# A change to a kernel

A Trainium2 kernel in Tile. Each change is traced through the code before it is run; then its result is given, and at the end why.

## The reference

~~~python
import jax, jax.numpy as jnp
from jax import lax
import numpy as np
D_MODEL = 2048
BATCH = 1
SEQ = 256
DEPTH = 1
N_HEADS = 16
HEAD_DIM = 128
D_LIN = N_HEADS * HEAD_DIM
CONV_QKV = 4
CHUNK = 64
POOL_WINDOWS = (2, 4, 8, 16)
N_POOL_GROUPS = len(POOL_WINDOWS)
D_POOL = D_MODEL
POOL_GROUP_DIM = D_POOL // N_POOL_GROUPS
D_FF = 5632
CONV_FFN = 3
EPS = 1e-6
D_IN_PROJ = 4 * D_LIN + 2 * N_HEADS + D_POOL + 2 * D_MODEL
kernel_name = "hybrid_gdn_pool_convglu_trunk"
def rmsnorm(x, w):
    xf = x.astype(jnp.float32)
    y = xf * lax.rsqrt(jnp.mean(xf * xf, axis=-1, keepdims=True) + EPS)
    return (y * w.astype(jnp.float32)).astype(x.dtype)
def l2norm(x):
    xf = x.astype(jnp.float32)
    return xf * lax.rsqrt(jnp.sum(xf * xf, axis=-1, keepdims=True) + EPS)
def causal_dwconv(x, w):
    width = w.shape[0]
    seq = x.shape[1]
    xp = jnp.pad(x, ((0, 0), (width - 1, 0), (0, 0)))
    y = xp[:, 0:seq] * w[0]
    for j in range(1, width):
        y = y + xp[:, j:j + seq] * w[j]
    return y
def gated_delta_rule(q, k, v, g, beta):
    f32 = jnp.float32
    q, k, v, g, beta = (t.astype(f32) for t in (q, k, v, g, beta))
    bsz, seq, nh, dk = q.shape
    dv = v.shape[-1]
    pad = (-seq) % CHUNK
    if pad:
        q, k, v = (jnp.pad(t, ((0, 0), (0, pad), (0, 0), (0, 0))) for t in (q, k, v))
        g, beta = (jnp.pad(t, ((0, 0), (0, pad), (0, 0))) for t in (g, beta))
    n_chunks = (seq + pad) // CHUNK
    def to_chunks(t):
        return t.reshape(bsz, n_chunks, CHUNK, nh, t.shape[-1]).transpose(0, 3, 1, 2, 4)
    q, k, v = to_chunks(q), to_chunks(k), to_chunks(v)
    g = g.reshape(bsz, n_chunks, CHUNK, nh).transpose(0, 3, 1, 2)
    beta = beta.reshape(bsz, n_chunks, CHUNK, nh).transpose(0, 3, 1, 2)
    g = jnp.cumsum(g, axis=-1)
    tril = jnp.tril(jnp.ones((CHUNK, CHUNK), dtype=bool))
    strict = jnp.tril(jnp.ones((CHUNK, CHUNK), dtype=bool), k=-1)
    diff = g[..., :, None] - g[..., None, :]
    decay = jnp.exp(jnp.where(tril, diff, -jnp.inf))
    k_beta = k * beta[..., None]
    v_beta = v * beta[..., None]
    lmat = jnp.where(strict, jnp.einsum('bhnid,bhnjd->bhnij', k_beta, k) * decay, 0.0)
    amat = lmat + jnp.eye(CHUNK, dtype=f32)
    rhs = jnp.concatenate([v_beta, k_beta * jnp.exp(g)[..., None]], axis=-1)
    sol = lax.linalg.triangular_solve(amat, rhs, left_side=True, lower=True, unit_diagonal=True)
    u_val = sol[..., :dv]
    w_cum = sol[..., dv:]
    attn_intra = jnp.einsum('bhnid,bhnjd->bhnij', q, k) * decay
    q_decay = q * jnp.exp(g)[..., None]
    k_to_end = k * jnp.exp(g[..., -1:] - g)[..., None]
    chunk_decay = jnp.exp(g[..., -1])
    xs = tuple(jnp.moveaxis(t, 2, 0) for t in (u_val, w_cum, q_decay, attn_intra, k_to_end, chunk_decay))
    def step(state, inp):
        u_c, w_c, qd_c, at_c, ke_c, dec_c = inp
        v_new = u_c - jnp.einsum('bhcd,bhdv->bhcv', w_c, state)
        o_c = jnp.einsum('bhcd,bhdv->bhcv', qd_c, state) + jnp.einsum('bhij,bhjv->bhiv', at_c, v_new)
        state = state * dec_c[..., None, None] + jnp.einsum('bhcd,bhcv->bhdv', ke_c, v_new)
        return state, o_c
    state0 = jnp.zeros((bsz, nh, dk, dv), dtype=f32)
    _, o = lax.scan(step, state0, xs)
    o = o.transpose(1, 0, 3, 2, 4).reshape(bsz, n_chunks * CHUNK, nh, dv)
    return o[:, :seq]
def causal_multiscale_pool(u):
    seq = u.shape[1]
    uf = u.astype(jnp.float32)
    cs = jnp.pad(jnp.cumsum(uf, axis=1), ((0, 0), (1, 0), (0, 0), (0, 0)))
    t = jnp.arange(seq)
    outs = []
    for gi, win in enumerate(POOL_WINDOWS):
        hi = cs[:, 1:, gi]
        lo = cs[:, jnp.maximum(t + 1 - win, 0), gi]
        cnt = jnp.minimum(t + 1, win).astype(jnp.float32)
        outs.append((hi - lo) / cnt[None, :, None])
    pooled = jnp.stack(outs, axis=2)
    return (pooled - uf).astype(u.dtype)
def setup_inputs(seed: int = 0) -> dict:
    key = jax.random.key(seed)
    ks = jax.random.split(key, 20)
    f32 = jnp.float32
    def nrm(k, shape, scale):
        return jax.random.normal(k, shape, f32) * scale
    def gain(k, shape):
        return 1.0 + 0.02 * jax.random.normal(k, shape, f32)
    x = jax.random.normal(ks[0], (BATCH, SEQ, D_MODEL), f32)
    a_init = jax.random.uniform(ks[4], (DEPTH, N_HEADS), f32, 1.0, 16.0)
    dt = jnp.exp(jax.random.uniform(ks[5], (DEPTH, N_HEADS), f32, np.log(1e-3), np.log(1e-1)))
    dt_bias = dt + jnp.log(-jnp.expm1(-dt))
    return {
        "x": x,
        "norm_mix_w": gain(ks[1], (DEPTH, D_MODEL)),
        "w_in": nrm(ks[2], (DEPTH, D_MODEL, D_IN_PROJ), D_MODEL ** -0.5),
        "conv_qkv_w": nrm(ks[3], (DEPTH, CONV_QKV, 3 * D_LIN), CONV_QKV ** -0.5),
        "a_log": jnp.log(a_init),
        "dt_bias": dt_bias,
        "gdn_norm_w": gain(ks[6], (DEPTH, HEAD_DIM)),
        "pool_w": nrm(ks[7], (DEPTH, N_POOL_GROUPS, POOL_GROUP_DIM, POOL_GROUP_DIM), POOL_GROUP_DIM ** -0.5),
        "pool_scale": gain(ks[8], (DEPTH, D_POOL)),
        "w_out": nrm(ks[9], (DEPTH, D_MODEL, D_MODEL), D_MODEL ** -0.5),
        "norm_ffn_w": gain(ks[10], (DEPTH, D_MODEL)),
        "w_up": nrm(ks[11], (DEPTH, D_MODEL, 2 * D_FF), D_MODEL ** -0.5),
        "conv_ffn_w": nrm(ks[12], (DEPTH, CONV_FFN, D_FF), CONV_FFN ** -0.5),
        "conv_ffn_b": nrm(ks[13], (DEPTH, D_FF), 0.02),
        "w_down": nrm(ks[14], (DEPTH, D_FF, D_MODEL), D_FF ** -0.5),
        "norm_final_w": gain(ks[15], (D_MODEL,)),
    }
def reference(x, norm_mix_w, w_in, conv_qkv_w, a_log, dt_bias, gdn_norm_w, pool_w, pool_scale,
              w_out, norm_ffn_w, w_up, conv_ffn_w, conv_ffn_b, w_down, norm_final_w):
    bsz, seq, _ = x.shape
    splits = np.cumsum([D_LIN, D_LIN, D_LIN, D_LIN, N_HEADS, N_HEADS, D_POOL, D_MODEL]).tolist()
    for l in range(DEPTH):
        h = rmsnorm(x, norm_mix_w[l])
        proj = jnp.einsum('bsd,de->bse', h, w_in[l])
        q, k, v, z, b_raw, a_raw, p_in, g_a, g_b = jnp.split(proj, splits, axis=-1)
        qkv = jax.nn.silu(causal_dwconv(jnp.concatenate([q, k, v], axis=-1), conv_qkv_w[l]))
        q, k, v = jnp.split(qkv, 3, axis=-1)
        q = l2norm(q.reshape(bsz, seq, N_HEADS, HEAD_DIM)) * (HEAD_DIM ** -0.5)
        k = l2norm(k.reshape(bsz, seq, N_HEADS, HEAD_DIM))
        v = v.reshape(bsz, seq, N_HEADS, HEAD_DIM)
        beta = jax.nn.sigmoid(b_raw.astype(jnp.float32))
        g_log = -jnp.exp(a_log[l].astype(jnp.float32)) * jax.nn.softplus(
            a_raw.astype(jnp.float32) + dt_bias[l].astype(jnp.float32))
        o = gated_delta_rule(q, k, v, g_log, beta).astype(x.dtype)
        o = rmsnorm(o, gdn_norm_w[l]) * jax.nn.silu(z.reshape(bsz, seq, N_HEADS, HEAD_DIM))
        y_a = o.reshape(bsz, seq, D_LIN)
        pooled = causal_multiscale_pool(p_in.reshape(bsz, seq, N_POOL_GROUPS, POOL_GROUP_DIM))
        y_b = jnp.einsum('bsgc,gcd->bsgd', pooled, pool_w[l]).reshape(bsz, seq, D_POOL) * pool_scale[l]
        mixed = jax.nn.sigmoid(g_a) * y_a + jax.nn.sigmoid(g_b) * y_b
        x = x + jnp.einsum('bsd,de->bse', mixed, w_out[l])
        h = rmsnorm(x, norm_ffn_w[l])
        gate, up = jnp.split(jnp.einsum('bsd,df->bsf', h, w_up[l]), 2, axis=-1)
        gate = causal_dwconv(gate, conv_ffn_w[l]) + conv_ffn_b[l]
        x = x + jnp.einsum('bsf,fd->bsd', jax.nn.gelu(gate, approximate=False) * up, w_down[l])
    return rmsnorm(x, norm_final_w)
_drawn_inputs = setup_inputs
def setup_inputs(seed=0):
    import zlib
    import numpy as np
    out = dict(_drawn_inputs(seed))
    spreads = {}
    factors = {'norm_mix_w': 3.73,
     'gdn_norm_w': 26.761,
     'pool_scale': 22.147,
     'norm_ffn_w': 15.191,
     'conv_ffn_b': 21.378,
     'norm_final_w': 7.545}
    for name, (base, spread) in spreads.items():
        noise = np.random.default_rng([zlib.crc32(name.encode()), seed]).standard_normal(out[name].shape)
        drawn = base * np.exp(spread * noise) if base else spread * noise
        out[name] = __import__('jax').numpy.asarray(drawn.astype(out[name].dtype))
    for name, factor in factors.items():
        out[name] = (out[name] * factor).astype(out[name].dtype)
    return out
~~~

## The kernel

This version passes the check below.

~~~python
from contextlib import ExitStack
import concourse.bass as bass
import concourse.tile as tile
from concourse import bass_utils, mybir
from concourse._compat import with_exitstack
F32 = mybir.dt.float32
F32R = mybir.dt.float32r
I32 = mybir.dt.int32
AF = mybir.ActivationFunctionType
ALU = mybir.AluOpType
P = 128
S = 256
D = 2048
NH = 16
KD = D // P
DFF = 5632
KF = DFF // P
EPS = 1e-6
WINDOWS = (2, 4, 8, 16)
PAD = 16
C_Q, C_K, C_V, C_Z = 0, 2048, 4096, 6144
C_B, C_P, C_GA, C_GB = 8192, 8224, 10272, 12320
B0 = 32
NR = P // B0
AHEAD = 2
WAIT = 5
@with_exitstack
def kernel_body(
    ctx: ExitStack,
    tc: tile.TileContext,
    x: bass.AP,
    norm_mix_w: bass.AP,
    w_in: bass.AP,
    conv_qkv_w: bass.AP,
    a_log: bass.AP,
    dt_bias: bass.AP,
    gdn_norm_w: bass.AP,
    pool_w: bass.AP,
    pool_scale: bass.AP,
    w_out: bass.AP,
    norm_ffn_w: bass.AP,
    w_up: bass.AP,
    conv_ffn_w: bass.AP,
    conv_ffn_b: bass.AP,
    w_down: bass.AP,
    norm_final_w: bass.AP,
    out: bass.AP,
):
    nc = tc.nc
    mm = nc.tensor.matmul
    cpool = ctx.enter_context(tc.tile_pool(name="cpool", bufs=1))
    big = ctx.enter_context(tc.tile_pool(name="big", bufs=1))
    wpool = ctx.enter_context(tc.tile_pool(name="wpool", bufs=3))
    dpool = ctx.enter_context(tc.tile_pool(name="dram", bufs=2, space=bass.MemoryType.DRAM))
    psm = ctx.enter_context(tc.tile_pool(name="psm", bufs=2, space=bass.MemoryType.PSUM))
    psg = ctx.enter_context(tc.tile_pool(name="psg", bufs=4, space=bass.MemoryType.PSUM))
    cnt = [0]
    def nm(s):
        cnt[0] += 1
        return f"{s}_{cnt[0]}"
    def pg(shape=(P, 512)):
        return psg.tile(list(shape), F32, tag="g", name=nm("psg"))
    def cols(w, base, nk):
        return [w[c * 256 : (c + 1) * 256, base : base + 512].rearrange("(k p) f -> p k f", p=P)
                for c in range(nk // 2)]
    srcs = []
    for g in range(4):
        for base in (C_K, C_Q, C_V, C_P, C_GB):
            srcs += cols(w_in[0], base + 512 * g, KD)
            if g == 0 and base == C_K:
                srcs += [w_in[0, c * 1024 : (c + 1) * 1024, C_B : C_B + P].rearrange("(k p) f -> p k f", p=P)
                         for c in range(2)]
        srcs += cols(pool_w[0, g], 0, 4)
        for base in (C_Z, C_GA):
            srcs += cols(w_in[0], base + 512 * g, KD)
    for c in range(4):
        srcs += cols(w_out[0], 512 * c, KD)
    for c in range(DFF // 512):
        srcs += cols(w_up[0], 512 * c, KD) + cols(w_up[0], DFF + 512 * c, KD)
    for c in range(4):
        srcs += cols(w_down[0], 512 * c, KF)
    made = []
    taken = [0]
    def weights():
        begin(taken[0] + AHEAD + 1)
        taken[0] += 1
        return made[taken[0] - 1]
    def begin(n):
        while len(made) < min(len(srcs), n):
            src = srcs[len(made)]
            shape = list(src.shape)
            raw = wpool.tile(shape, F32, tag="raw", name=nm("raw"), bufs=4)
            nc.sync.dma_start(raw, src)
            hi = wpool.tile(shape, F32R, tag="whi", name=nm("whi"))
            nc.scalar.copy(hi, raw)
            lo = wpool.tile(shape, F32R, tag="wlo", name=nm("wlo"))
            nc.vector.tensor_tensor(lo, raw, hi.bitcast(F32), op=ALU.subtract)
            made.append((hi, lo))
    side_work = [iter(())]
    def side():
        next(side_work[0], None)
    def drain():
        for _ in side_work[0]:
            pass
    def gemm_b(rh, rl, nk):
        ps = psm.tile([P, 4, S], F32, tag="m", name=nm("psm"))
        for c in range(nk // 2):
            hi, lo = weights()
            for kk in range(2):
                k = 2 * c + kk
                for f in range(4):
                    w = hi[:, kk, f * P : (f + 1) * P]
                    mm(ps[:, f, :], w, rh(k), start=(k == 0 and f % 2 == 0), stop=False,
                       skip_group_check=True)
                    mm(ps[:, f, :], w, rl(k), start=False, stop=False, skip_group_check=True)
                for f in range(4):
                    mm(ps[:, f, :], lo[:, kk, f * P : (f + 1) * P], rh(k), start=False,
                       stop=(k == nk - 1), skip_group_check=True)
                side()
        return ps
    def gemm_a(lh, ll, nk):
        ps = psm.tile([P, 2, 512], F32, tag="m", name=nm("psm"))
        for c in range(nk // 2):
            hi, lo = weights()
            for kk in range(2):
                k = 2 * c + kk
                for t in range(2):
                    mm(ps[:, t, :], lh(k, t), hi[:, kk, :], start=(k == 0), stop=False)
                    mm(ps[:, t, :], ll(k, t), hi[:, kk, :], start=False, stop=False)
                    mm(ps[:, t, :], lh(k, t), lo[:, kk, :], start=False, stop=(k == nk - 1))
                side()
        return ps
    ones = cpool.tile([P, P], F32, name="ones")
    nc.gpsimd.memset(ones, 1.0)
    ident = cpool.tile([P, P], F32, name="ident")
    nc.gpsimd.affine_select(ident, ones, pattern=[[-1, P]], compare_op=ALU.is_equal, fill=0.0, base=0,
                            channel_multiplier=1)
    epsx = cpool.tile([P, 2], F32, name="epsx")
    nc.gpsimd.memset(epsx, -0.5)
    def mtile(i, shape, dt, name):
        return big.tile(shape, dt, tag=f"m{i}", name=name)
    mix = tc.tile_pool(name="mix", bufs=1)
    mp = mix.__enter__()
    nmrows = mp.tile([KD, P], F32, tag="w1", name="nmrows")
    nc.scalar.dma_start(nmrows, norm_mix_w[0].rearrange("(r p) -> r p", p=P))
    x0 = []
    for c in range(4):
        xc = mtile(c, [P, 2, 512], F32, f"x0_{c}")
        nc.sync.dma_start(xc, x[0, :, c * 512 : (c + 1) * 512].rearrange("(t p) d -> p t d", p=P))
        x0.append(xc)
        begin(c + 1)
    nmw = cpool.tile([P, KD], F32, name="nmw")
    pv = pg()
    nc.tensor.transpose(pv[:, :KD], nmrows, ident[:KD, :KD])
    nc.vector.tensor_copy(nmw, pv[:, :KD])
    xhi = big.tile([P, KD, S], F32R, tag="xhi", name="xhi")
    xlo = big.tile([P, KD, S], F32R, tag="xlo", name="xlo")
    for k2 in range(KD // 2):
        pt = pg([P, 2, S])
        for kk in range(2):
            k = 2 * k2 + kk
            for t in range(2):
                nc.tensor.transpose(pt[:, kk, t * P : (t + 1) * P], x0[k // 4][:, t, (k % 4) * P : (k % 4 + 1) * P],
                                    ident)
        for kk in range(2):
            k = 2 * k2 + kk
            nc.scalar.activation(xhi[:, k, :], pt[:, kk, :], AF.Copy, scale=nmw[:, k : k + 1])
            nc.vector.scalar_tensor_tensor(xlo[:, k, :], pt[:, kk, :], nmw[:, k : k + 1], xhi[:, k, :].bitcast(F32),
                                           op0=ALU.mult, op1=ALU.subtract)
    def xh(k):
        return xhi[:, k, :]
    def xl(k):
        return xlo[:, k, :]
    ps_k0 = gemm_b(xh, xl, KD)
    NV = 16 + 16 + 1 + KF
    V_PS, V_FFN, V_GDN, V_CB = 0, 16, 32, 33
    vrows = mp.tile([NV, P], F32, tag="th", name="vrows")
    for off, n, src in ((V_PS, 16, pool_scale), (V_FFN, 16, norm_ffn_w), (V_GDN, 1, gdn_norm_w), (V_CB, KF, conv_ffn_b)):
        nc.scalar.dma_start(vrows[off : off + n, :], src[0].rearrange("(r p) -> r p", p=P))
    cqrows = mp.tile([96, 2, P], F32, tag="cy", bufs=2, name="cqrows")
    nc.scalar.dma_start(cqrows, conv_qkv_w.rearrange("o j (r p) -> (o j r) p", p=P)
                        .rearrange("(a q) p -> q a p", a=2))
    cfrows = mp.tile([66, 2, P], F32, tag="cy", bufs=2, name="cfrows")
    nc.scalar.dma_start(cfrows, conv_ffn_w.rearrange("o j (r p) -> (o j r) p", p=P)
                        .rearrange("(a q) p -> q a p", a=2))
    alb = cpool.tile([P, NH], F32, name="alb")
    nc.scalar.dma_start(alb, a_log[0].partition_broadcast(P))
    dtb = cpool.tile([P, NH], F32, name="dtb")
    nc.scalar.dma_start(dtb, dt_bias[0].partition_broadcast(P))
    vec = cpool.tile([P, NV], F32, name="vec")
    pv = pg()
    nc.tensor.transpose(pv[:, :NV], vrows, ident[:NV, :NV])
    nc.vector.tensor_copy(vec, pv[:, :NV])
    cqw = cpool.tile([P, 192], F32, name="cqw")
    pv = pg()
    for a in range(2):
        nc.tensor.transpose(pv[:, a * 96 : (a + 1) * 96], cqrows[:, a, :], ident[:96, :96])
    nc.vector.tensor_scalar(cqw, pv[:, :192], 0.5, None, op0=ALU.mult)
    cfw = cpool.tile([P, 132], F32, name="cfw")
    pv = pg()
    for a in range(2):
        nc.tensor.transpose(pv[:, a * 66 : (a + 1) * 66], cfrows[:, a, :], ident[:66, :66])
    nc.vector.tensor_copy(cfw, pv[:, :132])
    psh = cpool.tile([P, 16], F32, name="psh")
    nc.vector.tensor_scalar(psh, vec[:, V_PS : V_PS + 16], 0.5, None, op0=ALU.mult)
    gw4 = cpool.tile([P, 1], F32, name="gw4")
    nc.vector.tensor_scalar(gw4, vec[:, V_GDN : V_GDN + 1], 0.25, None, op0=ALU.mult)
    def rstd_rows(ssq, dst):
        ms = cpool.tile([P, 2], F32, name=nm("ms"))
        nc.vector.tensor_scalar(ms, ssq, 1.0 / D, EPS, op0=ALU.mult, op1=ALU.add)
        rs = cpool.tile([P, 2], F32, name=nm("rs"))
        nc.gpsimd.tensor_tensor(rs, ms, epsx, op=ALU.pow)
        if dst is None:
            return rs
        pr = pg()
        for t in range(2):
            dg = cpool.tile([P, P], F32, tag="diag", bufs=2, name=nm("diag"))
            nc.vector.tensor_scalar(dg, ident, rs[:, t : t + 1], None, op0=ALU.mult)
            mm(pr[:, t * P : (t + 1) * P], ones, dg, start=True, stop=True)
        nc.vector.tensor_copy(dst, pr[:, :S])
        return rs
    ssq4 = cpool.tile([P, 2, 4], F32, tag="ssq4", name="ssq4a")
    for c in range(4):
        for t in range(2):
            junk = cpool.tile([P, 512], F32, tag="sqj", name=nm("junk"))
            nc.scalar.activation(junk, x0[c][:, t, :], AF.Square, accum_out=ssq4[:, t, c : c + 1])
    ssq = cpool.tile([P, 2], F32, name="ssq")
    nc.vector.tensor_reduce(ssq, ssq4, axis=mybir.AxisListType.X, op=ALU.add)
    rb1 = cpool.tile([P, S], F32, tag="rb", name="rb1")
    rstd_rows(ssq, rb1)
    rb4 = rb1.unsqueeze(1).to_broadcast([P, 4, S])
    tri1 = mp.tile([P, 2, P], F32, name="tri1")
    nc.gpsimd.affine_select(tri1[:, 0, :], ones, pattern=[[1, P]], compare_op=ALU.is_ge, fill=0.0, base=0,
                            channel_multiplier=-1)
    nc.gpsimd.tensor_copy(tri1[:, 1, :], ones)
    low = mp.tile([P, P], F32, name="low")
    nc.gpsimd.affine_select(low, ones, pattern=[[-1, P]], compare_op=ALU.is_gt, fill=0.0, base=0,
                            channel_multiplier=1)
    onesr = mp.tile([P, P], F32R, name="onesr")
    nc.vector.tensor_copy(onesr, ones)
    lowr = mp.tile([P, P], F32R, name="lowr")
    nc.vector.tensor_copy(lowr, low)
    def same_block(b, name, tag):
        e = mp.tile([P, P // b, b], F32, tag=tag, name=name)
        o3 = ones.rearrange("p (n b) -> p n b", b=b)
        nc.gpsimd.affine_select(e, o3, pattern=[[-b, P // b], [0, b]], compare_op=ALU.is_ge, fill=0.0,
                                base=0, channel_multiplier=1)
        nc.gpsimd.affine_select(e, e, pattern=[[b, P // b], [0, b]], compare_op=ALU.is_ge, fill=0.0,
                                base=b - 1, channel_multiplier=-1)
        return e
    eb = same_block(B0, "eb", "eb")
    idb = mp.tile([P, 8, B0], F32, name="idb")
    for cq in range(4):
        pr = slice(32 * cq, 32 * cq + 32)
        nc.gpsimd.affine_select(idb[pr], ones[pr, 0:1].unsqueeze(2).to_broadcast([32, 8, B0]),
                                pattern=[[-1, 8], [1, B0]], compare_op=ALU.is_equal, fill=0.0, base=-8 * cq,
                                channel_multiplier=0)
    tio = mp.tile([P, PAD], F32, name="tio")
    nc.gpsimd.iota(tio, pattern=[[1, PAD]], base=1, channel_multiplier=0, allow_small_or_imprecise_dtypes=True)
    icnt = mp.tile([P, 4, PAD], F32, name="icnt")
    for g, w in enumerate(WINDOWS):
        nc.vector.tensor_scalar(icnt[:, g, :], tio, float(w), None, op0=ALU.min)
    nc.vector.reciprocal(icnt, icnt)
    pba = pg([P, S])
    for c in range(2):
        hi, lo = weights()
        for kk in range(8):
            k = 8 * c + kk
            mm(pba, hi[:, kk, :], xhi[:, k, :], start=(k == 0), stop=False)
            mm(pba, hi[:, kk, :], xlo[:, k, :], start=False, stop=False)
            mm(pba, lo[:, kk, :], xhi[:, k, :], start=False, stop=(k == KD - 1))
    bat = mp.tile([32, S], F32, tag="u", name="bat")
    nc.vector.tensor_tensor(bat, pba[:32, :], rb1[:32, :], op=ALU.mult)
    pbt = pg([P, 2, 32])
    for t in range(2):
        nc.tensor.transpose(pbt[:, t, :], bat[:, t * P : (t + 1) * P], ident[:32, :32])
    beta = mp.tile([P, 2, NH], F32, name="beta")
    nc.scalar.activation(beta, pbt[:, :, 0:NH], AF.Tanh, scale=0.5)
    nc.vector.tensor_scalar(beta, beta, 0.5, 0.5, op0=ALU.mult, op1=ALU.add)
    av = mp.tile([P, 2, NH], F32, name="av")
    nc.vector.tensor_tensor(av, pbt[:, :, NH : 2 * NH], dtb.unsqueeze(1).to_broadcast([P, 2, NH]), op=ALU.add)
    na = mp.tile([P, 2, NH], F32, name="na")
    nc.vector.tensor_scalar(na, av, -1.0, None, op0=ALU.mult)
    nc.vector.tensor_tensor(na, na, av, op=ALU.min)
    uu = mp.tile([P, 2, NH], F32, name="uu")
    nc.scalar.activation(uu, na, AF.Exp)
    s1 = mp.tile([P, 2, NH], F32, name="s1")
    nc.vector.tensor_scalar(s1, uu, 2.0, None, op0=ALU.add)
    nc.vector.reciprocal(s1, s1)
    nc.vector.tensor_tensor(s1, s1, uu, op=ALU.mult)
    s2 = mp.tile([P, 2, NH], F32, name="s2")
    nc.vector.tensor_tensor(s2, s1, s1, op=ALU.mult)
    lp = mp.tile([P, 2, NH], F32, name="lp")
    nc.vector.tensor_scalar(lp, s2, 2.0 / 19.0, 2.0 / 17.0, op0=ALU.mult, op1=ALU.add)
    for n in (15, 13, 11, 9, 7, 5, 3, 1):
        nc.vector.tensor_tensor(lp, lp, s2, op=ALU.mult)
        nc.vector.tensor_scalar(lp, lp, 2.0 / n, None, op0=ALU.add)
    nc.vector.tensor_tensor(lp, lp, s1, op=ALU.mult)
    nc.vector.tensor_scalar(av, av, 0.0, None, op0=ALU.max)
    nc.vector.tensor_tensor(lp, lp, av, op=ALU.add)
    ea = mp.tile([P, NH], F32, name="ea")
    nc.scalar.activation(ea, alb, AF.Exp)
    nc.vector.tensor_scalar(ea, ea, -1.0, None, op0=ALU.mult)
    glog = mp.tile([P, 2, NH], F32, name="glog")
    nc.vector.tensor_tensor(glog, lp, ea.unsqueeze(1).to_broadcast([P, 2, NH]), op=ALU.mult)
    ghi = mp.tile([P, 2, NH], F32R, name="ghi")
    nc.vector.tensor_copy(ghi, glog)
    glo = mp.tile([P, 2, NH], F32, name="glo")
    nc.vector.tensor_tensor(glo, glog, ghi.bitcast(F32), op=ALU.subtract)
    half = mp.tile([P, 2, 1], F32, name="half")
    nc.gpsimd.memset(half, 0.5)
    mhi = []
    mlo = []
    def conv_silu(ps, kind, g, dst):
        gs = mp.tile([P, 4, S], F32, tag="th", name=nm("cgs"))
        nc.vector.tensor_tensor(gs, ps, rb4, op=ALU.mult)
        y = mp.tile([P, 4, S], F32, tag="cy", bufs=2, name=nm("cy"))
        for f in range(4):
            r = kind * 16 + 4 * g + f
            def w(j):
                return cqw[:, j * 48 + r : j * 48 + r + 1]
            nc.scalar.activation(y[:, f, :], gs[:, f, :], AF.Copy, scale=w(3))
            for j in (2, 1, 0):
                s = 3 - j
                nc.vector.scalar_tensor_tensor(y[:, f, s:], gs[:, f, : S - s], w(j), y[:, f, s:],
                                               op0=ALU.mult, op1=ALU.add)
        th = mp.tile([P, 4, S], F32, tag="th", name=nm("th"))
        nc.scalar.activation(th, y, AF.Tanh)
        nc.vector.scalar_tensor_tensor(dst, th, 1.0, y, op0=ALU.add, op1=ALU.mult)
    def gdn(g, kq, vT, res):
        ga0 = mp.tile([P, 4, 512], F32, tag="ga0", name=nm("ga0"))
        ga1 = mp.tile([P, 4, 256], F32, tag="ga1", name=nm("ga1"))
        vt = mp.tile([P, 2, 4, P], F32, tag="vt", name=nm("vt"))
        ssk = mp.tile([P, 2, 4], F32, tag="ssk", name=nm("ssk"))
        nk = mp.tile([P, 2, 4], F32, tag="nk", name=nm("nk"))
        sj = mp.tile([P, 2, 4], F32, tag="sj", name=nm("sj"))
        dec0 = mp.tile([P, 4, S], F32, tag="dec0", name=nm("dec0"))
        dec1 = mp.tile([P, 4, P], F32, tag="dec1", name=nm("dec1"))
        for hp in range(2):
            h0 = 2 * hp
            rx = []
            for part, gp in (("h", ghi.bitcast(F32)), ("l", glo)):
                r0 = mp.tile([P, 2, 2, P], F32R, tag="r0" + part, name=nm("r0"))
                r1 = mp.tile([P, 2, P], F32R, tag="r1" + part, name=nm("r1"))
                for i in range(2):
                    hh = 4 * g + h0 + i
                    nc.vector.tensor_scalar(r0[:, i], tri1, gp[:, 0, hh : hh + 1], None, op0=ALU.mult)
                    nc.vector.tensor_scalar(r1[:, i], tri1[:, 0, :], gp[:, 1, hh : hh + 1], None, op0=ALU.mult)
                rx.append((r0, r1))
            yield
            pd0 = pg([P, 2, S])
            pd1 = pg([P, 2, P])
            for n, (r0, r1) in enumerate(rx):
                mm(pd0, lowr, r0, start=(n == 0), stop=False, skip_group_check=True)
                mm(pd1, lowr, r1, start=(n == 0), stop=(n == 1), skip_group_check=True)
            for n, (r0, r1) in enumerate(rx):
                mm(pd0[:, :, P:S], onesr, r1, start=False, stop=(n == 1), skip_group_check=True)
            nc.scalar.activation(dec0[:, h0 : h0 + 2, :], pd0, AF.Exp)
            nc.scalar.activation(dec1[:, h0 : h0 + 2, :], pd1, AF.Exp)
            for d in (dec0[:, h0 : h0 + 2, 0:P], dec1[:, h0 : h0 + 2, :]):
                nc.gpsimd.affine_select(d, d, pattern=[[0, 2], [1, P]], compare_op=ALU.is_ge, fill=0.0, base=0,
                                        channel_multiplier=-1)
            yield
        for hp in range(2):
            h0 = 2 * hp
            hs = slice(h0, h0 + 2)
            grams = []
            for h in (h0, h0 + 1):
                pg0 = pg()
                mm(pg0, kq[:, h, 0, 0:P], kq[:, h, :, :], start=True, stop=True)
                pg1 = pg([P, 2, P])
                mm(pg1, kq[:, h, 0, P:S], kq[:, h, :, P:S], start=True, stop=True)
                jk = mp.tile([P, P], F32, tag="jk", name=nm("jk"))
                for t, src in ((0, pg0[:, 0:P]), (1, pg1[:, 0, :])):
                    nc.vector.tensor_tensor_reduce(jk, src, ident, scale=1.0, scalar=0.0, op0=ALU.mult,
                                                   op1=ALU.add, accum_out=ssk[:, t, h : h + 1])
                grams.append((pg0, pg1))
                yield
            nc.vector.tensor_scalar(ssk[:, :, hs], ssk[:, :, hs], EPS, None, op0=ALU.add)
            nc.gpsimd.tensor_tensor(nk[:, :, hs], ssk[:, :, hs], half.to_broadcast([P, 2, 2]), op=ALU.pow)
            nc.vector.reciprocal(sj[:, :, hs], ssk[:, :, hs])
            nc.vector.tensor_tensor(sj[:, :, hs], sj[:, :, hs], beta[:, :, 4 * g + h0 : 4 * g + h0 + 2], op=ALU.mult)
            for h in (h0, h0 + 1):
                pg0, pg1 = grams[h - h0]
                nc.vector.scalar_tensor_tensor(ga0[:, h, :].rearrange("p (a s) -> p a s", a=2),
                                               pg0.rearrange("p (a s) -> p a s", a=2), sj[:, 0, h : h + 1],
                                               dec0[:, h, :].unsqueeze(1).to_broadcast([P, 2, S]),
                                               op0=ALU.mult, op1=ALU.mult)
                nc.vector.scalar_tensor_tensor(ga1[:, h, :].rearrange("p (a s) -> p a s", a=2),
                                               pg1, sj[:, 1, h : h + 1],
                                               dec1[:, h, :].unsqueeze(1).to_broadcast([P, 2, P]),
                                               op0=ALU.mult, op1=ALU.mult)
                yield
        def lt(h, t):
            return ga0[:, h, 0:P] if t == 0 else ga1[:, h, 0:P]
        cd = mp.tile([P, 2, 2, 2, B0], F32, tag="cd", name=nm("cd"))
        for r in range(NR):
            rs = slice(B0 * r, B0 * (r + 1))
            for t, gt in ((0, ga0), (1, ga1)):
                nc.gpsimd.tensor_copy(cd[rs, :, t], gt[rs, :, rs].rearrange("p (a i) c -> p a i c", a=2))
        cdd = dpool.tile([8, P, B0], F32, tag="cdd", name=nm("cdd"))
        nc.sync.dma_start(cdd.rearrange("q p i -> p q i"), cd.rearrange("p a t i c -> p (a t i) c"))
        lb = mp.tile([P, B0, B0], F32, tag="T", name=nm("lb"))
        for cq in range(4):
            nc.sync.dma_start(lb[32 * cq : 32 * cq + 32], cdd.rearrange("q (r j) i -> (q r) j i", j=B0))
        yield
        for h in (0, 1):
            pvt = pg([P, 2, P])
            for t in range(2):
                nc.tensor.transpose(pvt[:, t, :], vT[:, h, t * P : (t + 1) * P], ident)
            for t in range(2):
                nc.scalar.activation(vt[:, t, h, :], pvt[:, t, :], AF.Copy, scale=nk[:, t, h : h + 1])
            yield
        for h in (2, 3):
            yield
            pvt = pg([P, 2, P])
            for t in range(2):
                nc.tensor.transpose(pvt[:, t, :], vT[:, h, t * P : (t + 1) * P], ident)
            for t in range(2):
                nc.scalar.activation(vt[:, t, h, :], pvt[:, t, :], AF.Copy, scale=nk[:, t, h : h + 1])
        for _ in range(WAIT):
            yield
        tb = mp.tile([P, 8, B0], F32, tag="tb", name=nm("tb"))
        tmp = mp.tile([P, 8, B0], F32, tag="tmp", name=nm("tmp"))
        nc.vector.tensor_copy(tb, idb)
        for j in range(B0 - 1):
            tv = tmp[:, :, j + 1 :]
            nc.vector.tensor_tensor(tv, lb[:, j, j + 1 :].unsqueeze(1).to_broadcast([P, 8, B0 - 1 - j]),
                                    tb[:, :, j : j + 1].to_broadcast([P, 8, B0 - 1 - j]), op=ALU.mult)
            nc.vector.tensor_tensor(tb[:, :, j + 1 :], tb[:, :, j + 1 :], tv, op=ALU.subtract)
            if j % 3 == 2:
                yield
        tbd = dpool.tile([32, 4, 8 * B0], F32, tag="tbd", name=nm("tbd"))
        for cq in range(4):
            nc.sync.dma_start(tbd[:, cq], tb[32 * cq : 32 * cq + 32].rearrange("p c i -> p (c i)"))
        tct = mp.tile([P, 8, B0], F32, tag="r1l", name=nm("tct"))
        nc.sync.dma_start(tct, tbd.rearrange("(q r) a (c i) -> q (r a c) i", q=8, i=B0).rearrange("q p i -> p q i"))
        for _ in range(WAIT + 1):
            yield
        tcm = mp.tile([P, 8, B0], F32, tag="r1h", name=nm("tcm"))
        nc.vector.transpose(tcm.rearrange("p q c -> p (q c)"), tct.rearrange("p q c -> p (q c)"))
        Ta = mp.tile([P, 8, P], F32, tag="T", name=nm("T"))
        TTa = mp.tile([P, 8, P], F32, tag="TT", name=nm("TT"))
        for hf in range(2):
            for tc_, dst in ((tcm, Ta), (tct, TTa)):
                qs = slice(4 * hf, 4 * hf + 4)
                nc.gpsimd.tensor_tensor(dst[:, qs].rearrange("p q (r c) -> p q r c", c=B0),
                                        tc_[:, qs].unsqueeze(2).to_broadcast([P, 4, NR, B0]),
                                        eb.unsqueeze(1).to_broadcast([P, 4, NR, B0]), op=ALU.mult)
            yield
        probs = [(t, i) for t in range(2) for i in range(2)]
        T = [Ta[:, 4 * hp : 4 * hp + 4].rearrange("p (t i) c -> p t i c", t=2) for hp in range(2)]
        TT = [TTa[:, 4 * hp : 4 * hp + 4].rearrange("p (t i) c -> p t i c", t=2) for hp in range(2)]
        U = []
        for hp in range(2):
            pu = pg([P, 2, 2, P])
            for t, i in probs:
                mm(pu[:, t, i, :], lt(2 * hp + i, t), T[hp][:, t, i, :], start=True, stop=True)
            u = mp.tile([P, 2, 2, P], F32, tag="U", bufs=2, name=nm("U"))
            nc.scalar.copy(u, pu)
            U.append(u)
            yield
        for hp in range(2):
            px = pg([P, 2, 2, P])
            for t, i in probs:
                mm(px[:, t, i, :], TT[hp][:, t, i, :], U[hp][:, t, i, :], start=True, stop=True)
            for o in (0, 64):
                nc.vector.tensor_scalar(T[hp][o + 32 : o + 64, :, :, o : o + 32],
                                        px[o + 32 : o + 64, :, :, o : o + 32], -1.0, None, op0=ALU.mult)
            yield
        for hp in range(2):
            pt = pg([P, 2, 2, P])
            for t, i in probs:
                nc.tensor.transpose(pt[:, t, i, :], T[hp][:, t, i, :], ident)
            nc.scalar.copy(TT[hp], pt)
            yield
        lo, up = slice(0, 64), slice(64, 128)
        U = []
        for hp in range(2):
            pu = pg([P, 2, 2, 64])
            for t, i in probs:
                mm(pu[up, t, i, :], lt(2 * hp + i, t)[lo, up], T[hp][lo, t, i, lo], start=True, stop=True)
            u = mp.tile([P, 2, 2, 64], F32, tag="U", bufs=2, name=nm("U"))
            nc.scalar.copy(u[up], pu[up])
            U.append(u)
        yield
        for hp in range(2):
            px = pg([P, 2, 2, 64])
            for t, i in probs:
                mm(px[lo, t, i, :], U[hp][up, t, i, :], TT[hp][up, t, i, up], start=True, stop=True)
            nc.vector.tensor_scalar(TT[hp][lo, :, :, up], px[lo], -1.0, None, op0=ALU.mult)
        yield
        w1 = mp.tile([P, 4, P], F32, tag="w1", name=nm("w1"))
        w2 = mp.tile([P, 4, P], F32, tag="w2", name=nm("w2"))
        pw = pg([P, 4, P])
        for h in range(4):
            mm(pw[:, h, :], TT[h // 2][:, 0, h % 2, :], vt[:, 0, h, :], start=True, stop=True)
        nc.scalar.copy(w1, pw)
        yield
        pr = pg([P, 4, P])
        for h in range(4):
            mm(pr[:, h, :], ga0[:, h, P : 2 * P], w1[:, h, :], start=True, stop=True)
        nc.vector.tensor_tensor(vt[:, 1], vt[:, 1], pr, op=ALU.subtract)
        yield
        pw = pg([P, 4, P])
        for h in range(4):
            mm(pw[:, h, :], TT[h // 2][:, 1, h % 2, :], vt[:, 1, h, :], start=True, stop=True)
        nc.scalar.copy(w2, pw)
        yield
        on = mp.tile([P, 4, S], F32, tag="dec0", name=nm("on"))
        ro = mp.tile([P, 2, 4], F32, tag="ro", name=nm("ro"))
        pos = []
        o2 = []
        for hp in range(2):
            hs = slice(2 * hp, 2 * hp + 2)
            po = pg([P, 2, S])
            for i in range(2):
                h = 2 * hp + i
                mm(po[:, i, :], w1[:, h, :], ga0[:, h, 256:512], start=(i == 0), stop=False,
                   skip_group_check=True)
                mm(po[:, i, P:S], w2[:, h, :], ga1[:, h, P : 2 * P], start=False, stop=True,
                   skip_group_check=True)
            q2 = kq[:, hs, 1, :]
            nc.gpsimd.tensor_tensor(q2, q2, q2, op=ALU.mult)
            nc.gpsimd.tensor_scalar(q2, q2, EPS * P, None, op0=ALU.mult)
            o2 = kq[:, hs, 0, :]
            nc.scalar.activation(o2, po, AF.Square, scale=float(P) ** -0.5)
            nc.gpsimd.tensor_tensor(o2, o2, q2, op=ALU.add)
            nc.scalar.copy(on[:, hs, :], po)
            yield
        yield
        pn = pg([P, 2, 4])
        for t in range(2):
            for h in range(4):
                mm(pn[:, t, h : h + 1], kq[:, h, 0, t * P : (t + 1) * P], ones[:, 0:1], start=True, stop=True)
        nc.vector.tensor_scalar(ro, pn, EPS * EPS * P, None, op0=ALU.add)
        nc.gpsimd.tensor_tensor(ro, ro, epsx[:, 0:1].unsqueeze(2).to_broadcast([P, 2, 4]), op=ALU.pow)
        row = dpool.tile([P, 8], F32, tag="row", name=nm("row"))
        nc.sync.dma_start(row, ro.rearrange("p t h -> p (t h)"))
        rob = mp.tile([P, 8 * P], F32, tag="T", name=nm("rob"))
        nc.sync.dma_start(rob, row.rearrange("k q -> (k q)").partition_broadcast(P))
        for _ in range(WAIT + 2):
            yield
        for hp in range(2):
            oh = on[:, 2 * hp : 2 * hp + 2, :].rearrange("p i (t k) -> p i t k", t=2)
            rv = rob.rearrange("p (k t h) -> p h t k", t=2, h=4)[:, 2 * hp : 2 * hp + 2]
            nc.gpsimd.tensor_tensor(oh, oh, rv, op=ALU.mult)
        res.append(on)
    for g in range(4):
        kq = mp.tile([P, 4, 2, S], F32, tag="kq", bufs=1, name=nm("kq"))
        vT = mp.tile([P, 4, S], F32, tag="vT", bufs=1, name=nm("vT"))
        for kind, dst in ((1, kq[:, :, 0, :]), (0, kq[:, :, 1, :]), (2, vT)):
            ps = ps_k0 if kind == 1 and g == 0 else gemm_b(xh, xl, KD)
            conv_silu(ps, kind, g, dst)
        res = []
        side_work[0] = gdn(g, kq, vT, res)
        win = WINDOWS[g]
        ps = gemm_b(xh, xl, KD)
        phi = mp.tile([P, 4, S], F32R, tag="phi", name=nm("phi"))
        plo = mp.tile([P, 4, S], F32R, tag="plo", name=nm("plo"))
        for hf in range(2):
            fs = slice(2 * hf, 2 * hf + 2)
            u = mp.tile([P, 2, PAD + S], F32, tag="u", name=nm("u"))
            nc.gpsimd.memset(u[:, :, 0:PAD], 0.0)
            nc.vector.tensor_tensor(u[:, :, PAD:], ps[:, fs, :], rb4[:, fs, :], op=ALU.mult)
            src = u
            sh = 1
            k = 0
            while sh < win:
                nx = mp.tile([P, 2, PAD + S], F32, tag=f"ws{k % 2}", name=nm("ws"))
                if 2 * sh < win:
                    nc.gpsimd.memset(nx[:, :, 0:sh], 0.0)
                nc.gpsimd.tensor_tensor(nx[:, :, sh:], src[:, :, sh:], src[:, :, : PAD + S - sh], op=ALU.add)
                src = nx
                sh *= 2
                k += 1
            pl = mp.tile([P, 2, PAD + S], F32, tag=f"ws{k % 2}", name=nm("pl"))[:, :, PAD:]
            nc.gpsimd.tensor_scalar(pl, src[:, :, PAD:], 1.0 / win, None, op0=ALU.mult)
            nc.gpsimd.tensor_tensor(pl[:, :, 0:PAD], src[:, :, PAD : 2 * PAD],
                                    icnt[:, g, :].unsqueeze(1).to_broadcast([P, 2, PAD]), op=ALU.mult)
            nc.gpsimd.tensor_tensor(pl, pl, u[:, :, PAD:], op=ALU.subtract)
            nc.scalar.copy(phi[:, fs, :], pl)
            nc.vector.tensor_tensor(plo[:, fs, :], pl, phi[:, fs, :].bitcast(F32), op=ALU.subtract)
        ps = gemm_b(xh, xl, KD)
        tb = mp.tile([P, 4, S], F32, tag="th", name=nm("tb"))
        nc.vector.tensor_tensor(tb, ps, rb4, op=ALU.mult)
        nc.scalar.activation(tb, tb, AF.Tanh, scale=0.5)
        ps = gemm_b(lambda k: phi[:, k, :], lambda k: plo[:, k, :], 4)
        yb = mp.tile([P, 4, S], F32, tag="cy", bufs=2, name=nm("yb"))
        for f in range(4):
            nc.scalar.activation(yb[:, f, :], ps[:, f, :], AF.Copy, scale=psh[:, 4 * g + f : 4 * g + f + 1])
        nc.vector.scalar_tensor_tensor(yb, tb, 1.0, yb, op0=ALU.add, op1=ALU.mult)
        ps = gemm_b(xh, xl, KD)
        tz = mp.tile([P, 4, S], F32, tag="th", name=nm("tz"))
        sz = mp.tile([P, 4, S], F32, tag="cy", bufs=2, name=nm("sz"))
        nc.vector.tensor_tensor(sz, ps, rb4, op=ALU.mult)
        nc.scalar.activation(tz, sz, AF.Tanh, scale=0.5)
        nc.vector.scalar_tensor_tensor(sz, tz, 1.0, sz, op0=ALU.add, op1=ALU.mult)
        ps = gemm_b(xh, xl, KD)
        ta = mp.tile([P, 4, S], F32, tag="th", name=nm("ta"))
        nc.vector.tensor_tensor(ta, ps, rb4, op=ALU.mult)
        nc.scalar.activation(ta, ta, AF.Tanh, scale=0.5)
        nc.vector.scalar_tensor_tensor(sz, ta, 1.0, sz, op0=ALU.add, op1=ALU.mult)
        drain()
        nc.vector.scalar_tensor_tensor(sz, res[0], gw4, sz, op0=ALU.mult, op1=ALU.mult)
        nc.vector.tensor_tensor(sz, sz, yb, op=ALU.add)
        mh = mtile(g, [P, 4, S], F32R, f"mhi{g}")
        ml = mtile(4 + g, [P, 4, S], F32R, f"mlo{g}")
        nc.scalar.copy(mh, sz)
        nc.vector.tensor_tensor(ml, sz, mh.bitcast(F32), op=ALU.subtract)
        mhi.append(mh)
        mlo.append(ml)
    mix.__exit__(None, None, None)
    def at(tiles):
        return lambda k, t: tiles[k // 4][:, k % 4, t * P : (t + 1) * P]
    fp = ctx.enter_context(tc.tile_pool(name="ffn", bufs=1))
    xt = fp.tile([P, 2, D], F32, name="xt")
    nc.scalar.dma_start(xt, x[0].rearrange("(t p) d -> p t d", p=P))
    fhi = big.tile([P, KD, S], F32R, tag="xhi", name="fhi")
    flo = big.tile([P, KD, S], F32R, tag="xlo", name="flo")
    ssq4 = cpool.tile([P, 2, 4], F32, tag="ssq4", name="ssq4b")
    for c in range(4):
        ps = gemm_a(at(mhi), at(mlo), KD)
        xs = xt[:, :, c * 512 : (c + 1) * 512]
        nc.vector.tensor_tensor(xs, xs, ps, op=ALU.add)
        for t in range(2):
            jk = cpool.tile([P, 512], F32, tag="sqj", name=nm("sqj"))
            nc.scalar.activation(jk, xs[:, t, :], AF.Square, accum_out=ssq4[:, t, c : c + 1])
        for k2 in range(2):
            pt = pg([P, 2, S])
            for kk in range(2):
                k = 4 * c + 2 * k2 + kk
                for t in range(2):
                    nc.tensor.transpose(pt[:, kk, t * P : (t + 1) * P], xt[:, t, k * P : (k + 1) * P], ident)
            for kk in range(2):
                k = 4 * c + 2 * k2 + kk
                nw = vec[:, V_FFN + k : V_FFN + k + 1]
                nc.scalar.activation(fhi[:, k, :], pt[:, kk, :], AF.Copy, scale=nw)
                nc.vector.scalar_tensor_tensor(flo[:, k, :], pt[:, kk, :], nw, fhi[:, k, :].bitcast(F32),
                                               op0=ALU.mult, op1=ALU.subtract)
    ssq2 = cpool.tile([P, 2], F32, name="ssq2")
    nc.vector.tensor_reduce(ssq2, ssq4, axis=mybir.AxisListType.X, op=ALU.add)
    rb2 = cpool.tile([P, S], F32, tag="rb", name="rb2")
    rstd_rows(ssq2, rb2)
    hhi = []
    hlo = []
    rb2b = rb2.unsqueeze(1).to_broadcast([P, 4, S])
    for c in range(DFF // 512):
        ps = gemm_b(lambda k: fhi[:, k, :], lambda k: flo[:, k, :], KD)
        gs = fp.tile([P, 4, S], F32, tag="gs", bufs=2, name=nm("gs"))
        nc.vector.tensor_tensor(gs, ps, rb2b, op=ALU.mult)
        y = fp.tile([P, 4, S], F32, tag="y", name=nm("y"))
        for f in range(4):
            r = 4 * c + f
            nc.vector.tensor_scalar(y[:, f, :], gs[:, f, :], cfw[:, 2 * KF + r : 2 * KF + r + 1],
                                    vec[:, V_CB + r : V_CB + r + 1], op0=ALU.mult, op1=ALU.add)
            for j in (1, 0):
                s = 2 - j
                nc.vector.scalar_tensor_tensor(y[:, f, s:], gs[:, f, : S - s], cfw[:, j * KF + r : j * KF + r + 1],
                                               y[:, f, s:], op0=ALU.mult, op1=ALU.add)
        nc.scalar.activation(y, y, AF.Gelu)
        nc.gpsimd.tensor_tensor(y, y, rb2b, op=ALU.mult)
        ps = gemm_b(lambda k: fhi[:, k, :], lambda k: flo[:, k, :], KD)
        nc.vector.tensor_tensor(gs, ps, y, op=ALU.mult)
        if c < 4:
            hh = mtile(c, [P, 4, S], F32R, f"hhi{c}")
            hl = mtile(4 + c, [P, 4, S], F32R, f"hlo{c}")
        else:
            hh = fp.tile([P, 4, S], F32R, name=f"hhi{c}")
            hl = fp.tile([P, 4, S], F32R, name=f"hlo{c}")
        nc.scalar.copy(hh, gs)
        nc.vector.tensor_tensor(hl, gs, hh.bitcast(F32), op=ALU.subtract)
        hhi.append(hh)
        hlo.append(hl)
    nfin = big.tile([P, D], F32, tag="xhi", name="nfin")
    nc.scalar.dma_start(nfin, norm_final_w.partition_broadcast(P))
    ssq5 = cpool.tile([P, 2, 4], F32, name="ssq5")
    for c in range(4):
        ps = gemm_a(at(hhi), at(hlo), KF)
        xs = xt[:, :, c * 512 : (c + 1) * 512]
        nc.vector.tensor_tensor(xs, xs, ps, op=ALU.add)
        for t in range(2):
            jk = cpool.tile([P, 512], F32, tag="sqj", name=nm("sqj"))
            nc.scalar.activation(jk, xs[:, t, :], AF.Square, accum_out=ssq5[:, t, c : c + 1])
    ssq6 = cpool.tile([P, 2], F32, name="ssq6")
    nc.vector.tensor_reduce(ssq6, ssq5, axis=mybir.AxisListType.X, op=ALU.add)
    rs = rstd_rows(ssq6, None)
    for c in range(4):
        for t in range(2):
            xs = xt[:, t, c * 512 : (c + 1) * 512]
            nc.vector.scalar_tensor_tensor(xs, xs, rs[:, t : t + 1], nfin[:, c * 512 : (c + 1) * 512],
                                           op0=ALU.mult, op1=ALU.mult)
            nc.sync.dma_start(out[0, t * P : (t + 1) * P, c * 512 : (c + 1) * 512], xs)
_INS = ["x", "norm_mix_w", "w_in", "conv_qkv_w", "a_log", "dt_bias", "gdn_norm_w", "pool_w", "pool_scale",
        "w_out", "norm_ffn_w", "w_up", "conv_ffn_w", "conv_ffn_b", "w_down", "norm_final_w"]
_OUTS = [((1, 256, 2048), "float32")]
def kernel(**inputs):
    import numpy as _np
    import concourse.bacc as _bacc
    import concourse.tile as _tile
    from concourse import mybir as _mybir
    from concourse.bass_utils import run_bass_kernel_spmd as _run
    nc = _bacc.Bacc("TRN2", target_bir_lowering=False, num_devices=1)
    arrays, args = {}, []
    for name in _INS:
        a = _np.ascontiguousarray(inputs[name])
        if a.dtype.kind in "iu":
            a = a.astype(_np.int64)
        arrays[f"in_{name}_dram"] = a
        args.append(nc.dram_tensor(f"in_{name}_dram", a.shape, _mybir.dt.from_np(a.dtype), kind="ExternalInput").ap())
    for i, (shape, dtype) in enumerate(_OUTS):
        dt = _mybir.dt.from_np(_np.dtype(dtype))
        args.append(nc.dram_tensor(f"out_{i}_dram", shape, dt, kind="ExternalOutput").ap())
    with _tile.TileContext(nc, schedule_with_timeline_sim=True) as tc:
        kernel_body(tc, *args)
    r = _run(nc, [arrays], core_ids=[0])
    got = tuple(r.results[0][f"out_{i}_dram"] for i in range(len(_OUTS)))
    return got[0]
~~~

## The check

Each version is built for the chip and then run in the instruction-level simulator with its race detector on. The run must end, and the outputs must be finite and agree with the reference within bounds. A version can fail by a data race, a semaphore race, a deadlock, NaN or inf, wrong values, a read of memory that it has not written, or a refusal by the build. The simulator fills memory that was never written with NaN and refuses most reads of bytes that still belong to an earlier tile. Tile gives a tile its slot at its first write; tiles of one tag take their slots in the order in which the code first writes them, while other ready work may be reordered; a deadlock over slots is found when the kernel is built.

## Change 1, to the kernel above

~~~diff
--- before.py
+++ after.py
@@ -59,7 +59,9 @@
         cnt[0] += 1
         return f"{s}_{cnt[0]}"
     def pg(shape=(P, 512)):
-        return psg.tile(list(shape), F32, tag="g", name=nm("psg"))
+        import sys as _s
+        n_=nm("psg"); print("PSG",n_,shape,_s._getframe(1).f_lineno)
+        return psg.tile(list(shape), F32, tag="g", name=n_)
     def cols(w, base, nk):
         return [w[c * 256 : (c + 1) * 256, base : base + 512].rearrange("(k p) f -> p k f", p=P)
                 for c in range(nk // 2)]
@@ -550,10 +552,11 @@
         kq = mp.tile([P, 4, 2, S], F32, tag="kq", bufs=1, name=nm("kq"))
         vT = mp.tile([P, 4, S], F32, tag="vT", bufs=1, name=nm("vT"))
         for kind, dst in ((1, kq[:, :, 0, :]), (0, kq[:, :, 1, :]), (2, vT)):
+            if kind == 2:
+                res = []
+                side_work[0] = gdn(g, kq, vT, res)
             ps = ps_k0 if kind == 1 and g == 0 else gemm_b(xh, xl, KD)
             conv_silu(ps, kind, g, dst)
-        res = []
-        side_work[0] = gdn(g, kq, vT, res)
         win = WINDOWS[g]
         ps = gemm_b(xh, xl, KD)
         phi = mp.tile([P, 4, S], F32R, tag="phi", name=nm("phi"))
~~~

### Trace

1. Hunks.
- Hunk 1: `pg` gains a `print` of name, shape and caller line. The pool `psg` (bufs=4), tag "g" and shapes stay.
- Hunk 2: `res = []` and `side_work[0] = gdn(g, kq, vT, res)` move ahead of the v GEMM (`kind == 2`). This touches `vT` (tag "vT", bufs=1), `kq`, tag "g", and the trace position of every `gdn` segment.

2. Hunk 1 calls `nm("psg")` once per tile, as before. `_s._getframe(1).f_lineno` is host Python and emits no instruction. The device program is unaltered by it.

3. New pacing. `gemm_b` calls `side()` once per k, so `gemm_b(xh, xl, KD)` makes 16 calls of `next`. These 16 now happen inside the v GEMM. The line `conv_silu(ps, kind, g, dst)` with `dst = vT` is traced only after that GEMM returns. Which segments of `gdn` do the 16 calls reach?

4. Yield count for g = 0, where call n runs up to yield n.
- Decay loop, two yields per hp: calls 1 to 4.
- Gram loop hp=0: the grams of h=0,1 are calls 5 and 6; the `ga0`/`ga1` writes are calls 7 and 8.
- hp=1: calls 9 to 12.
- `cd`, `cdd`, `lb`, then `yield`: call 13.
- `for h in (0, 1)`: call 14 (k=13) traces `nc.tensor.transpose(pvt[:, t, :], vT[:, h, t * P : (t + 1) * P], ident)` for h=0. Call 15 (k=14) traces it for h=1.
- `for h in (2, 3)` opens with `yield`: call 16 (k=15) does nothing.
- Call 17 falls at k=0 of the pool-input GEMM, after `conv_silu`, and handles h=2. Call 18 handles h=3.

So heads 0 and 1 of each group read `vT` during the v GEMM, and heads 2 and 3 read it afterwards.

5. Are the reads of calls 1 to 13 covered? `ghi`, `glo`, `tri1`, `lowr`, `onesr`, `beta` and `half` are written before `for g in range(4)`. `kq[:, :, 0, :]` (kind 1) and `kq[:, :, 1, :]` (kind 0) are written by the two earlier `conv_silu` calls, since the tuple order is 1, 0, 2. `mm(pg0, kq[:, h, 0, 0:P], kq[:, h, :, :], ...)` therefore follows both writers. `dec0`, `ga0`, `ga1`, `ssk` and `cd` are each written inside the generator before use.

6. Who writes `vT` before call 14? The only writer is the last line of `conv_silu`: `nc.vector.scalar_tensor_tensor(dst, th, 1.0, y, ...)`. It depends on `gs = ps * rb4`, which needs the finished accumulation, `stop=(k == nk - 1)` at k=15. In trace order that write comes after calls 14 and 15. Tile derives dependencies from the trace order, so the transposes of `vT[:, 0, 0:128]`, `vT[:, 0, 128:256]` and the same columns of h=1 have no earlier writer. The later write is ordered after them as a write after read, so the pair is not an unordered race.

7. What do those reads see?
- g=0: `vT` (4 × 256 × 4 = 4096 bytes per partition) has never been written. The bytes are unwritten or belong to another tile.
- g=1 to 3: tag "vT" has one slot, and the new `vT` gets it at its first write. A read before then addresses bytes of the previous group's `vT`.
- The first offending access is a read by a tile with no write behind it. The builder's handling of that is not printed. If the read went through at g=0, NaN would pass into `pvt`, `vt[:, t, 0:2, :]`, `w1`, `on` and the output.

8. Do the slots deadlock first?
- Tag "g": the gram loop holds four tiles (`pg0` and `pg1` for two heads). Their last readers are in calls 7 and 8 and need only `sj` and `dec0`/`dec1`, not the v GEMM. `pvt` is released by ScalarE copies needing `nk`, which is written in calls 7 and 11.
- Tag "m": the v GEMM's `ps` takes one of two slots, and the q slot frees after its `gs` read.
- Tags "dec0" and "T": the previous group's `on` and `rob` are consumed at and after `drain()`, before this group starts.
No cycle appears among these tags.

9. Later segments arrive 16 calls earlier. The writes into `kq` (`q2`, `o2`) still follow the grams. `res.append(on)` runs no later than `drain()`, and surplus `next(..., None)` calls are harmless. `gdn` uses none of the tags "th", "cy", "u" or "ws", so the shift creates no shared-slot conflict with the main loop.

10. Weighing. The fault in steps 6 and 7 is fixed by trace order and occurs on every schedule, first at g=0, k=13 of the v GEMM, in the transpose of `vT[:, 0, 0:128]`. It ranks first. The NaN in the output is its consequence. A build refusal or slot stall on a tile read before its first write is possible but rests on builder behaviour that is not printed. The forecast is a read of memory never written.

Verdict before the run: it reads memory that it has not written, or goes out of bounds (chance of passing: 2 in 100).

### Result

The version produced NaN or inf.

~~~text
NonfiniteError: psg_155_1238 has 16384 nan elements, 100%
~~~

## Trying a fix

Steps 4, 6 and 7 found this fault. The message's 16384 NaN elements are 128 × 128, one `vT` transpose, so `psg_155_1238` is likely head 0's `pvt`. A repair must trace both early transposes after `conv_silu`; three empty segments before them do so.

~~~diff
--- before.py
+++ after.py
@@ -407,4 +407,6 @@
             nc.sync.dma_start(lb[32 * cq : 32 * cq + 32], cdd.rearrange("q (r j) i -> (q r) j i", j=B0))
         yield
+        for _ in range(3):
+            yield
         for h in (0, 1):
             pvt = pg([P, 2, P])
~~~

Calls 14 to 16 now stop at the added yields, so call 17, at k=0 of the pool-input GEMM, traces head 0 after `vT` is written. Heads 1 to 3 follow. The generator then has 64 yields against 84 `side()` calls per group, and `drain()` remains. No tile or slot is added. The decay and gram work still overlaps the v GEMM; the residual risk is a scheduling fault that the NaN hid. Chance of passing: 92 in 100.

The patched version passed the check.

The run confirms that three yields cure the fault in the simulator; the patched version was not run on a chip. Every group's first read of `vT` is now traced after its write, and the decay, gram and `cd` work is still traced within the v GEMM. Calls 14 to 16 trace nothing. The margin is exact: two added yields would leave head 0 in call 16, before `conv_silu`. The `print` in `pg` stays.

## Why change 1 failed

Tile derives dependencies from trace order, so a read traced before its tile's only writer does not wait for it; by the check's rule, never-written memory holds NaN. Counting the `nm` calls from the start gives number 155 to the `pvt` that call 14 makes for head 0 of group 0, so the tile in the message is that one. In the original kernel the generator was created after `conv_silu` had written `vT`, so no segment could read it early.

A chip would be harmed too (not run): heads 0 and 1 of each group would use stale SBUF bytes as v.

The trace in hindsight. The cause was forecast correctly, and steps 4 and 6 decided it. The form differed: the read was not refused and surfaced as NaN in `pvt`, which step 7 named as the alternative; step 10 mentioned NaN only as the consequence in the output.

Step 8 has a false detail: "`on` and `rob` are consumed at and after `drain()`". In the failing version `rob` is read in call 62, at k=9 of the z GEMM, before `drain()`; only `on` is read after it. The conclusion of no cycle stands, and the patched version's pass agrees with it.

Steps 7 and 10 left the builder's handling open. The result settles it: the build neither refused the kernel nor found a slot deadlock. The stale-tile case for g=1 to 3 is not shown by any run.

To carry over. When a generator of side work is started earlier in the trace, count its yields against the calls that advance it, and check that each read of a tile passed to it is traced after the write of the bytes that it reads. A read of a never-written tile can surface as NaN in the next tile, not as a refusal.
